# A change to a kernel

A Trainium2 kernel in raw Bass. Each change is traced through the code before it is run; then its result is given, and at the end why.

## The inputs

From the reference program:

~~~python
D_MODEL = 2048
BATCH = 1
SEQ = 256
DEPTH = 1
N_MEM = 256
NORM_EPS = 1e-6
SSD_WIDTH = D_MODEL // 2
SSD_HEAD_DIM = 64
SSD_HEADS = SSD_WIDTH // SSD_HEAD_DIM
SSD_GROUPS = 2
SSD_HEADS_PER_GROUP = SSD_HEADS // SSD_GROUPS
SSD_STATE = 128
SSD_CONV = 4
SSD_CHUNK = 128
SSD_CONV_DIM = SSD_WIDTH + 2 * SSD_GROUPS * SSD_STATE
SSD_IN = SSD_WIDTH + SSD_CONV_DIM + SSD_HEADS
RWKV_WIDTH = D_MODEL - SSD_WIDTH
RWKV_HEAD_DIM = 64
RWKV_HEADS = RWKV_WIDTH // RWKV_HEAD_DIM
RWKV_DECAY_RANK = 96
RWKV_AAA_RANK = 96
RWKV_GATE_RANK = 256
RWKV_IN = 3 * RWKV_WIDTH + RWKV_DECAY_RANK + RWKV_AAA_RANK + RWKV_GATE_RANK
RWKV_LN_EPS = 64e-5
MIX_WIDTH = SSD_WIDTH + RWKV_WIDTH
D_IN = SSD_IN + RWKV_IN
XATTN_HEADS = 4
XATTN_HEAD_DIM = D_MODEL // XATTN_HEADS
D_FF = 4 * D_MODEL
GRID_W = 64
CTX_LEN = 256
D_MIX = D_MODEL
HEAD_DIM = 128
NA_WIDTH = D_MIX // 2
NA_HEADS = NA_WIDTH // HEAD_DIM
NA_KH = 8
NA_KW = 16
FN_WIDTH = D_MIX // 4
FN_GROUPS = 4
HY_ORDER = 2
HY_BANDS = 16
def setup_inputs(seed=0):
    out = dict(first_inputs(seed))
    for name, value in second_inputs(seed + 1).items():
        if name != "x":
            out[name + "_2"] = value
    return out
def setup_inputs(seed=0):
    import zlib
    import numpy as np
    out = dict(_drawn_inputs(seed))
    spreads = {}
    factors = {'norm_mix_g': 2.709,
     'ssd_conv_b': 6.753,
     'ssd_norm_g': 4.999,
     'rwkv_w2': 7.308,
     'rwkv_a0': 4.184,
     'rwkv_k_k': 4.581,
     'rwkv_k_a': 3.123,
     'rwkv_ln_w': 8.0,
     'rwkv_ln_b': 8.0,
     'norm_x_g': 8.0,
     'norm_mem_g': 8.0,
     'norm_ffn_g': 3.398,
     'final_norm_g': 2.852,
     'norm1_g_2': 8.0,
     'norm2_g_2': 21.844,
     'na_rpb_2': 64.0,
     'hy_conv_b_2': 40.078,
     'hy_b1_2': 7.274,
     'hy_b2_2': 8.0,
     'hy_freq_2': 8.0,
     'hy_bias_2': 8.0,
     'mix_norm_g_2': 35.392,
     'ffn_conv_b_2': 24.304,
     'final_norm_g_2': 20.679}
    for name, (base, spread) in spreads.items():
        noise = np.random.default_rng([zlib.crc32(name.encode()), seed]).standard_normal(out[name].shape)
        drawn = base * np.exp(spread * noise) if base else spread * noise
        out[name] = jnp.asarray(drawn.astype(out[name].dtype))
    for name, factor in factors.items():
        out[name] = (out[name] * factor).astype(out[name].dtype)
    return out
~~~

## The kernel

This version passes the check below. Parts that the changes do not touch are left out, as marked.

~~~python
from contextlib import ExitStack
from itertools import accumulate, islice
import concourse.bass as bass
from concourse import mybir
F32 = mybir.dt.float32
F32R = mybir.dt.float32r
ACT = mybir.ActivationFunctionType
ALU = mybir.AluOpType
AX_X = mybir.AxisListType.X
ADD, SUB, MUL, MAX, MIN = ALU.add, ALU.subtract, ALU.mult, ALU.max, ALU.min
P = 128
T = 256
# ... lines 13 to 29 left out
COLS = [("norm_mix_g", 16), ("conv_w", 48), ("conv_b", 12), ("ssd_g", 8), ("ssd_d", 8), ("dt_bias", 1),
# ... lines 31 to 34 left out
        ("hy_b2", 1), ("hy_freq", 1), ("one", 1), ("eps6", 1), ("eps64", 1), ("zero", 1)]
MATS = ["ident", "ones", "bones"]
MATS1 = ["cm", "l1", "t1", "t2", "t4", "t8", "t16", "t32", "strict", "incl"]
def offsets(items):
    out, at = {}, 0
# ... lines 40 to 43 left out
class Count:
    def __init__(self, sem, by):
        self.sem, self.by, self.n, self.points, self.total = sem, by, 0, {}, 0
    def up(self, *points):
        self.n += self.by
        for point in points:
            self.points[point] = self.n
        return self.sem, self.by
    def at(self, *point):
        return self.sem, self.points.get(point[0] if len(point) == 1 else point, self.by)
    def now(self):
        return self.sem, self.n
    def end(self):
        return self.sem, max(self.total, self.by)
# ... lines 58 to 118 left out
def weave(main, extra, per, times=1):
# ... lines 120 to 135 left out
def build(nc, A_, out):
    top = ExitStack()
    with top:
# ... lines 139 to 144 left out
        def scope(side="left"):
# ... lines 146 to 148 left out
        PSUM = top.enter_context(nc.psum_tensor("psum", [P, 8, 512], F32))
# ... lines 150 to 156 left out
        MT = new("mats", [P, len(MATS) * P])
# ... lines 158 to 161 left out
        ident, ones, bones = (MT[:, i * P:(i + 1) * P] for i in range(3))
# ... lines 163 to 194 left out
        rk, new = scope("right")
# ... lines 196 to 218 left out
        LD, CC, IC, KK, RT = (new(n, [P, 4, T]) for n in ("rld", "rc", "ric", "rkk", "rrt"))
        BT, KT, VT, AT = (new(n, [P, 2, 512]) for n in ("rbt", "rkt", "rvt", "rat"))
        LA, MB, MK, XI = (new(n, [P, 2, 512]) for n in ("rla", "rmb", "rmk", "rxt"))
# ... lines 222 to 228 left out
        SQR, RN, KM = (t[:, :, :].rearrange("p a n -> p (a n)").rearrange("p (j t) -> p j t", t=T) for t in (LA, MB, MK))
        B2, K2R = SQR, KM
        G2 = CC[:, :, :].rearrange("p a t -> p (a t)").rearrange("p (k n) -> p k n", k=2)
        M1C = M1[:, 0:len(MATS1) * P].rearrange("p (i t) -> p i t", t=P)
        mask = {n: M1C[:, i, 0:64] for i, n in enumerate(["eye"] + MATS1[1:])}
# ... lines 234 to 236 left out
        xt, new = scope("right")
        XT = new("xt", [P, 16, T])
        r0, new = scope("right")
# ... lines 240 to 254 left out
        r1, new = scope("right")
# ... lines 256 to 302 left out
        GP = new("gp", [P, 4, T + 2])
# ... lines 304 to 308 left out
        def col(name, j=0, rows=P):
            return PK[0:rows, off[name] + j:off[name] + j + 1]
# ... lines 311 to 316 left out
        fn, spt, ssd, mem, rw, mx = (Stage(count, n) for n in ("fnorm", "spec", "ssd", "mem", "rwkv", "mix"))
        res, xat, ctx, ff1, sn = (Stage(count, n) for n in ("res", "xattn", "ctx", "ffn1", "norm2"))
        inn, nat, hyn, fou, mgd, ff2 = (Stage(count, n) for n in ("inner", "na", "hyena", "fourier", "merged", "ffn2"))
# ... lines 320 to 323 left out
        d_xt, d_kx, d_cx, d_ms, d_df, d_fc, d_sp, d_out = (landing(n) for n in ("xt", "kx", "cx", "ms", "df", "fc", "sp", "out"))
# ... lines 325 to 330 left out
        def plan(name, w, k0, kt, spans, by, together=1):
            PL[name] = []
            for group in [spans[:together]] + [[span] for span in spans[together:]]:
                ck = min(CS // group[0][1], 4)
                ids = [[] for _ in group]
                for (c0, n), mine in zip(group, ids):
                    PL[name].append((len(blocks_made), c0, n, mine))
                    blocks_made.append(by)
                for k in range(0, kt, ck):
                    m = min(ck, kt - k)
                    for (c0, n), mine in zip(group, ids):
# ... lines 342 to 370 left out
        made(plan("xo", "xattn_wo", 0, 16, cols(0, 2048, 256), "v", 2))
# ... lines 372 to 394 left out
        def landed(e, i):
            e.wait_ge(w_in[i % NR].sem, 16 * (i // NR + 1))
# ... lines 397 to 481 left out
        def gemm_wide_p(e, blocks, X, need, carry=None, each_k=False):
            for i, bi, ci, g, n, k0, m, ids in in_order(blocks):
# ... lines 484 to 491 left out
                for j, kk in [(j, kk) for kk in range(m) for j in range(nt)] if singly else [(j, kk) for j in range(nt) for kk in range(m)]:
# ... lines 493 to 496 left out
                    e.matmul(both_of(g, j), w_hi[:, kk, s:s + 128], X[:, k, :], start=k == 0, stop=False, skip_group_check=True)
                    x = e.matmul(first_of(g, j), w_lo[:, kk, s:s + 128], X[:, k, 0:T], start=False, stop=last, skip_group_check=True)
# ... lines 499 to 559 left out
        def ada_first_v(e):
            e.wait_ge(*d_mt.at("all"))
            e.reduce_max(CB[:, :], ident.rearrange("p (c r) -> p r c", r=32)[:, 0:2, :], AX_X).then_inc(*ada.v.up("comb"))
# ... lines 563 to 660 left out
        def norm_a(e, s, src, tmp, rs, n_eps, H, gain=None, shift=None, need=None):
            if need:
                need(e)
            e.activation(tmp[:, 0:4, :], src[:, 0:4, :], ACT.Square).then_inc(*s.a.up(("sq", 0)))
            yield
            for g in range(1, 4):
                if g > 1:
                    e.wait_ge(*s.g.at("sum", g - 1))
                e.activation(tmp[:, 4:8, :], src[:, 4 * g:4 * g + 4, :], ACT.Square).then_inc(*s.a.up(("sq", g)))
# ... lines 670 to 724 left out
        def norm_v(e, s, src, tmp, rs, H, L, gain, shift, free=None, gains=None):
# ... lines 726 to 737 left out
            yield from normed_v(e, s, src, tmp, rs, H, L, gain, shift)
        def normed_v(e, s, src, tmp, rs, H, L, gain, shift):
# ... lines 740 to 743 left out
            for g in range(4):
# ... lines 745 to 747 left out
                if shift:
                    x = e.tensor_tensor(t, src[:, 4 * g:4 * g + 4, :], bc(rs, 1, [P, 4, T]), MUL)
                else:
                    for j in range(4):
                        x = e.scalar_tensor_tensor(t[:, j, :], src[:, 4 * g + j, :], gain(4 * g + j), rs, MUL, MUL)
# ... lines 753 to 760 left out
        def sums_a(e, s, src, tmp, rs, rc=None, weight=None):
            e.activation(tmp[:, 0:4, :], src[:, 0:4, :], ACT.Square).then_inc(*s.a.up(("sq", 0)))
            yield weight
            for g in range(1, 4):
                if g > 1:
                    e.wait_ge(*s.g.at("sum", g - 1))
                e.activation(tmp[:, 4:8, :], src[:, 4 * g:4 * g + 4, :], ACT.Square).then_inc(*s.a.up(("sq", g)))
# ... lines 768 to 871 left out
        def spectrum_v(e):
            d = [HD[:, i, :] for i in range(3)]
            yield
            for layer, bias in enumerate(("hy_b1", "hy_b2")):
                e.wait_ge(*spt.p.at("layer", layer))
                e.tensor_scalar(d[0], PSUM[0:64, 6 + layer, 0:T], col(bias, rows=64), col("hy_freq", rows=64), ADD,
# ... lines 878 to 887 left out
                e.tensor_scalar(d[0], d[0], 3.1415925, -3.1415925, MIN, MAX).then_inc(*spt.v.up(("turned", layer)))
# ... lines 889 to 902 left out
        def spectrum_a(e):
            d = [HD[:, i, :] for i in range(3)]
            yield
            for layer in range(2):
                e.wait_ge(*spt.v.at("turned", layer))
# ... lines 908 to 943 left out
        def ssd_v(e):
# ... lines 945 to 956 left out
            e.tensor_scalar(d[0], d[0], col("dt_bias", rows=16), None, ADD).then_inc(*ssd.v.up())
# ... lines 958 to 977 left out
            for c in range(2):
                e.wait_ge(*ssd.p.at("xt", c))
# ... lines 980 to 985 left out
            for c in range(2):
# ... lines 987 to 992 left out
                for b in range(4, 8):
                    h4 = slice(4 * b - 16, 4 * b - 12)
# ... lines 995 to 1039 left out
        def ssd_a(e):
# ... lines 1041 to 1045 left out
            e.activation(d[2][:, 0:1], col("a_log", rows=16), ACT.Exp)
# ... lines 1047 to 1050 left out
            e.activation(d[1], d[1], ACT.Ln, bias=col("one", rows=16)).then_inc(*ssd.a.up("ln"))
# ... lines 1052 to 1058 left out
            for c in range(2):
# ... lines 1060 to 1063 left out
                for b in range(4, 8):
                    h4 = slice(4 * b - 16, 4 * b - 12)
# ... lines 1066 to 1091 left out
        def ssd_p(e):
# ... lines 1093 to 1099 left out
            for c in range(2):
                e.transpose(PSUM[:, 4, 32 * c:32 * c + 16], d[0][:, 128 * c:128 * c + 128], ident[0:16, 0:16])
                x = e.transpose(PSUM[:, 4, 32 * c + 16:32 * c + 32], CSR[:, 128 * c:128 * c + 128], ident[0:16, 0:16])
            x.then_inc(*ssd.p.up("dtt"))
            e.wait_ge(*ssd.a.at("xs", 3))
            for c in range(2):
                for g in range(2):
                    sl = slice(3 + 128 * c, 131 + 128 * c)
# ... lines 1108 to 1110 left out
            for g in range(2):
                x = e.transpose(PSUM[:, 6, g * 128:g * 128 + 128], XB[:, 8 + g, 3:131], ident)
# ... lines 1113 to 1115 left out
            for c in range(2):
# ... lines 1117 to 1120 left out
                for j in range(8):
                    x = e.transpose(PSUM[:, 4 + 2 * c + j // 4, (j % 4) * 128:(j % 4) * 128 + 128],
                                    XB[:, j, 3 + 128 * c:131 + 128 * c], ident)
                x.then_inc(*ssd.p.up(("xt", c)))
# ... lines 1125 to 1161 left out
            for b in range(4, 8):
                for j in (2 * b - 8, 2 * b - 7):
                    for c in range(2):
                        x = e.transpose(PSUM[:, b, (j % 2) * T + 128 * c:(j % 2) * T + 128 * c + 128],
                                        YK[:, c, 128 * j:128 * j + 128], ident)
                x.then_inc(*ssd.p.up(("yt", b)))
            yield
            for g in range(2):
                yield
                e.wait_ge(*ssd.a.at("zsq", g))
                for i in range(4):
                    x = e.matmul(PSUM[:, 4 + g, 0:T], ones, ZZ[:, 4 * g + i, :], start=i == 0, stop=i == 3)
                x.then_inc(*ssd.p.up(("ss", g)))
                yield
        def row(j):
            return (j + 2) % 28
        def UU(a, b):
            return RK[:, row(a):row(a) + b - a, 1:T + 1]
        def U(j):
            return RK[:, row(j), 1:T + 1]
        def two(b):
            return PSUM[:, b:b + 2, :].rearrange("p b (j t) -> p (b j) t", t=T)
        def flat(t):
            return t.rearrange("p a t -> p (a t)")
        LEVELS = (2, 4, 8, 16, 32)
        def m8(n):
            return bc(mask[n], 1, [P, 8, 64])
        def m24(n):
            return bc(bc(mask[n], 1, [P, 4, 64]), 1, [P, 2, 4, 64])
        def by8(t):
            return t.rearrange("p (h t) -> p h t", t=64)
        def by24(t):
# ... lines 1194 to 1199 stand in the diff
                self.key, self.b0, self.b1 = (hf, tq), 4 + 2 * tq, 5 + 2 * tq
                self.LT, self.LV = flat(KK[:, :, :])[:, c], flat(IC[:, :, :])[:, c]
                self.X = flat(RK[:, row(8 + 4 * hf):row(8 + 4 * hf) + 4, :])[:, c]
                self.Z, self.ML, self.XT = X4[:, tq, :], X4[:, 2 + tq, :], XI[:, tq, :]
                self.LA, self.MB, self.MK = LA[:, tq, :], MB[:, tq, :], MK[:, tq, :]
                self.A, self.B, self.K, self.V = AT[:, tq, :], BT[:, tq, :], KT[:, tq, :], VT[:, tq, :]
                self.W, self.Q, self.G, self.C = self.Z, self.ML, self.X, self.A
        def load_w2(e, hf):
            c = slice(512 * hf, 512 * hf + 512)
            e.dma_start(BT[0:96, 0, :], A_["rw2"][:, c]).then_inc(*d_w2.up())
            e.dma_start(KT[0:96, 0, :], A_["ra2"][:, c]).then_inc(*d_w2.up(("half", hf)))
        def mixing_g(e):
            e.tensor_tensor(M1C[:, 1:10, 0:64], M1C[:, 1:10, 0:64], M1C[:, 1:10, 64:128], ADD).then_inc(*rw.g.up())
            e.tensor_tensor(M1C[:, 0, 0:64], ident[:, 0:64], ident[:, 64:128], ADD).then_inc(*rw.g.up("masks"))
            for n in range(14):
                e.wait_ge(*ev_v.at("rwkv", 2 * n + 1))
                if n > 2:
                    e.wait_ge(*rw.v.at("mix", n - 3))
                e.tensor_tensor(RING[n % 3], RK[:, row(2 * n):row(2 * n) + 2, 0:T], UU(2 * n, 2 * n + 2), SUB).then_inc(*rw.g.up(("shift", n)))
        def half_g(e, hf):
            c0, p0 = 512 * hf, 4 * hf
            rr, kq = UU(p0, p0 + 4), UU(8 + p0, 12 + p0)
            pce = bc(PCE[:, :, :], 3, [P, 4, 4, 64])
            yield
            yield 0.5
            yield
# ... lines 1226 to 1237 left out
            e.tensor_tensor(IC[:, :, :], IC[:, :, :], KK[:, :, :], MUL).then_inc(*rw.g.up(("ick", hf)))
            yield
            e.wait_ge(*rw.v.at("b", hf))
            e.tensor_tensor(B2.rearrange("p j (n t) -> p j n t", t=64), IC[:, :, :].rearrange("p j (n t) -> p j n t", t=64), pce,
                            MUL).then_inc(*rw.g.up(("b2", hf)))
            e.wait_ge(*rw.v.at("kt", hf))
            e.tensor_tensor(K2R.rearrange("p j (n t) -> p j n t", t=64), CC[:, :, :].rearrange("p j (n t) -> p j n t", t=64), pce,
# ... lines 1245 to 1249 left out
            e.wait_ge(*rw.p.at("mk", hf, 1))
            e.dma_start(G2, A_["rg2"].rearrange("(k p) n -> p k n", p=P)[:, :, c0:c0 + 512]).then_inc(*d_g2.up(("half", hf)))
# ... lines 1252 to 1257 left out
            if hf:
                e.wait_ge(*rw.p.at("s3", 1))
                e.dma_start(XT[:, :, :], A_["x"]).then_inc(*d_xt.up("all"))
            yield f"half{hf}"
        def pair_g(e, hf, tq):
# ... lines 1263 to 1267 left out
            e.tensor_tensor(by8(t.ML), by8(t.LT), m8("t2"), MUL).then_inc(*rw.g.up(("ml", *t.key, 2)))
# ... lines 1269 to 1271 left out
            for s in LEVELS:
                yield 0.5
                if s < 32:
                    e.wait_ge(*rw.p.at("z", *t.key, s))
                    e.tensor_tensor(by8(t.ML), by8(t.LT), m8(f"t{2 * s}"), MUL).then_inc(*rw.g.up(("ml", *t.key, 2 * s)))
                yield 0.5
            e.tensor_tensor(EP[:, tq, :].rearrange("p (j c) -> p j c", c=64), bc(mask["eye"], 1, [P, 4, 64]),
# ... lines 1279 to 1291 left out
        def half_v(e, hf):
# ... lines 1293 to 1299 left out
            e.tensor_scalar(LD[:, :, :], LD[:, :, :], -0.6065306597126334, None, MUL).then_inc(*rw.v.up())
            e.wait_ge(*rw.v.now())
            for j in range(4):
                x = e.tensor_tensor_scan(CC[:, j, :], rm64, LD[:, j, :], 0.0, MUL, ADD)
# ... lines 1304 to 1306 left out
            e.tensor_tensor(LD[:, :, :], CC[:, :, :], LD[:, :, :], SUB).then_inc(*rw.v.up(("cum", hf)))
# ... lines 1308 to 1313 left out
            e.tensor_copy(PCE[:, :, :], RT[:, :, 63::64]).then_inc(*rw.v.up(("pce", hf)))
            yield 0.5
            e.wait_ge(*rw.v.at("pce", hf))
            e.tensor_tensor(RT[:, :, :], RT[:, :, :], rr, MUL).then_inc(*rw.v.up(("rt", hf)))
# ... lines 1318 to 1327 left out
            e.scalar_tensor_tensor(LD[:, :, :], LD[:, :, :], -1.0, KK[:, :, :], MUL, MUL).then_inc(*rw.v.up(("al", hf)))
# ... lines 1329 to 1331 left out
            e.tensor_tensor(IC[:, :, :], IC[:, :, :], CC[:, :, :], MUL).then_inc(*rw.v.up(("b", hf)))
            e.tensor_tensor(CC[:, :, :], CC[:, :, :], kq, MUL).then_inc(*rw.v.up(("kt", hf)))
# ... lines 1334 to 1344 left out
            e.wait_ge(*rw.p.at("y2", hf, 3))
            chunk_sum(e, 3, 5, hf)
            yield
            e.wait_ge(*rw.p.at("mu", hf))
            e.scalar_tensor_tensor(LD[:, :, :], two(4), -1.0 / 64, LD[:, :, :], MUL, ADD).then_inc(*rw.v.up(("centred", hf)))
            yield
            e.wait_ge(*rw.a.at("sd", hf))
            e.reciprocal(IC[:, :, :], IC[:, :, :]).then_inc(*rw.v.up())
            e.wait_ge(*rw.v.now())
            e.tensor_tensor(LD[:, :, :], LD[:, :, :], IC[:, :, :], MUL).then_inc(*rw.v.up(("normed", hf)))
            yield
            e.wait_ge(*rw.a.at("ln", hf))
            e.tensor_tensor(rr, rr, LD[:, :, :], ADD).then_inc(*rw.v.up())
            e.wait_ge(*rw.v.now())
            e.wait_ge(*rw.p.at("gate", hf))
            e.tensor_tensor(rr, rr, two(4), MUL).then_inc(*rw.v.up(("out", hf)))
            yield f"half{hf}"
        def chunk_sum(e, n, bank, hf):
            y = LD[:, :, 64 * n:64 * n + 64]
            e.wait_ge(*rw.a.at("y1", hf, n // 2))
            e.tensor_tensor(y, y, PSUM[:, bank, 0:T].rearrange("p (j t) -> p j t", t=64), ADD).then_inc(*rw.v.up(("y", hf, n)))
        def pair_v(e, hf, tq):
            t = Pair(hf, tq)
            yield 0.5
            yield 0.5
            e.wait_ge(*rw.g.at("masks"))
# ... lines 1371 to 1393 stand in the diff
                e.tensor_tensor(t.XT, t.XT, PSUM[:, t.b0, :], ADD).then_inc(*rw.v.up(("xt", *t.key, s)))
# ... lines 1395 to 1402 stand in the diff
            e.wait_ge(*rw.g.at("ep", *t.key))
            e.tensor_tensor(t.G[:, 0:T], PSUM[:, 4 + 2 * tq + cl, 0:T], EP[:, tq, :], ADD).then_inc(*rw.v.up(("g", *t.key)))
            for c in (0, 1) if tq else (1,):
                r = RT[:, :, 128 * tq + 64 * c:128 * tq + 64 * c + 64]
                x = e.tensor_tensor(r, r, PSUM[:, 4 + 2 * tq + c, T:512].rearrange("p (j t) -> p j t", t=64), ADD)
            x.then_inc(*rw.v.up(("ym", *t.key)))
            yield 0.5
            yield 0.5
        def mixing_a(e):
            e.wait_ge(*rw.v.at("mix", 13))
            e.activation(TW[:, :], RK[0:96, row(24), 1:T + 1], ACT.Tanh)
            e.activation(UU(26, 28), UU(26, 28), ACT.Sigmoid).then_inc(*rw.a.up("tw"))
        def half_a(e, hf):
            p0 = 4 * hf
            yield
            e.wait_ge(*rw.p.at("w2", hf))
            for j in range(4):
                x = e.activation(LD[:, j, :], two(4)[:, j, :], ACT.Sigmoid, bias=col("w0", p0 + j))
            x.then_inc(*rw.a.up(("ld", hf)))
            yield 0.5
            e.wait_ge(*rw.p.at("a2", hf))
            for j in range(4):
                x = e.activation(IC[:, j, :], two(6)[:, j, :], ACT.Sigmoid, bias=col("a0", p0 + j))
            x.then_inc(*rw.a.up(("ic", hf)))
            yield
            e.wait_ge(*rw.v.at("mix", 13))
# ... lines 1429 to 1436 left out
            for j in range(4):
                x = e.activation(KM[:, j, :], IC[:, j, :], ACT.Identity, scale=col("k_a", p0 + j), bias=OK[:, p0 + j:p0 + j + 1])
# ... lines 1439 to 1441 left out
            e.activation(LD[:, :, :], LD[:, :, :], ACT.Exp).then_inc(*rw.a.up(("eld", hf)))
            yield 0.5
            e.activation(RT[:, :, :], CC[:, :, :], ACT.Exp).then_inc(*rw.a.up(("rt", hf)))
            e.activation(CC[:, :, :], CC[:, :, :], ACT.Exp, scale=-1.0).then_inc(*rw.a.up(("ec", hf)))
# ... lines 1446 to 1462 left out
            e.activation(KK[:, :, :], LD[:, :, :], ACT.Square).then_inc(*rw.a.up(("vsq", hf)))
            yield
            e.wait_ge(*rw.p.at("var", hf))
            e.activation(IC[:, :, :], two(6), ACT.Sqrt, bias=col("eps64"), scale=1.0 / 64).then_inc(*rw.a.up(("sd", hf)))
            e.wait_ge(*rw.v.at("normed", hf))
            for j in range(4):
                x = e.activation(LD[:, j, :], LD[:, j, :], ACT.Identity, scale=col("ln_w", p0 + j), bias=col("ln_b", p0 + j))
            x.then_inc(*rw.a.up(("ln", hf)))
            yield
            yield f"half{hf}"
        def pair_a(e, hf, tq):
            t = Pair(hf, tq)
            e.wait_ge(*rw.p.at("at", *t.key))
            e.activation(t.A, PSUM[:, t.b0, :], ACT.Copy)
            e.wait_ge(*rw.p.at("vt", *t.key))
            e.activation(t.V, PSUM[:, t.b1, :], ACT.Copy).then_inc(*rw.a.up(("vt", *t.key)))
            yield 0.5
            e.wait_ge(*rw.p.at("bt", *t.key))
            e.activation(t.B, PSUM[:, t.b0, :], ACT.Copy)
            e.wait_ge(*rw.p.at("kt", *t.key))
            e.activation(t.K, PSUM[:, t.b1, :], ACT.Copy).then_inc(*rw.a.up(("kt", *t.key)))
            yield 0.5
            e.wait_ge(*rw.p.at("x", *t.key))
            e.activation(by24(t.LT), both_banks(tq, 0), ACT.Copy).then_inc(*rw.a.up(("lt", *t.key)))
            yield 0.5
            yield 0.5
# ... lines 1489 to 1499 stand in the diff
            e.activation(t.C.rearrange("p (b n) -> p b n", b=2), PSUM[:, t.b0:t.b0 + 2, 0:T], ACT.Copy).then_inc(*rw.a.up(("c", *t.key)))
            e.activation(LD[:, :, 128 * tq:128 * tq + 128].rearrange("p j (b t) -> p b j t", b=2), both_banks(tq, 1),
                         ACT.Copy).then_inc(*rw.a.up(("y1", *t.key)))
            yield 0.5
        def half_p(e, hf):
            p0 = 4 * hf
            yield
            e.wait_ge(*d_w2.at("half", hf))
            e.wait_ge(*rw.a.at("tw"))
            e.wait_ge(*rw.v.at("mix", 13))
            if hf:
                e.wait_ge(*rw.v.at("out", 0))
            for j in range(4):
                x = e.matmul(two(4)[:, j, :], BT[0:96, 0, 128 * j:128 * j + 128], TW[:, :], start=True, stop=True)
            x.then_inc(*rw.p.up(("w2", hf)))
            for j in range(4):
                x = e.matmul(two(6)[:, j, :], KT[0:96, 0, 128 * j:128 * j + 128], RK[0:96, row(25), 1:T + 1], start=True, stop=True)
            x.then_inc(*rw.p.up(("a2", hf)))
            yield 0.5
            yield
            yield 0.5
            yield 0.5
            yield
            e.wait_ge(*rw.a.at("sq", hf))
            for j in range(4):
# ... lines 1525 to 1541 left out
            for n, key in ((1, "s2"), (2, "s3")):
                if n == 1:
                    e.wait_ge(*rw.a.at("y1", hf, 1))
                    e.wait_ge(*rw.v.at("ym", hf, 1))
                else:
                    e.wait_ge(*rw.v.at("s2", hf))
                for h in range(8):
                    q, j = h % 2, h // 2
                    x = e.matmul(PSUM[64 * q:64 * q + 64, 2 + 2 * n, 64 * j:64 * j + 64], cell(pairs[n // 2].G, q, 64 * j),
                                 cell(states[n], q, 64 * j), start=True, stop=True)
                x.then_inc(*rw.p.up((key, hf)))
                with_state(e, hf, n, 3 + 2 * n, states[n])
                yield
            e.wait_ge(*rw.v.at("s3", hf))
            e.wait_ge(*rw.v.at("y", hf, 1))
            with_state(e, hf, 3, 5, states[3])
            yield
            e.wait_ge(*rw.v.at("y", hf, 3))
            for j in range(4):
                x = e.matmul(two(4)[:, j, :], bones, LD[:, j, :], start=True, stop=True)
            x.then_inc(*rw.p.up(("mu", hf)))
            yield
            e.wait_ge(*rw.a.at("vsq", hf))
            for j in range(4):
                x = e.matmul(two(6)[:, j, :], bones, KK[:, j, :], start=True, stop=True)
            x.then_inc(*rw.p.up(("var", hf)))
            yield
            e.wait_ge(*d_g2.at("half", hf))
            for j in range(4):
                for k in range(2):
                    x = e.matmul(two(4)[:, j, :], G2[:, k, 128 * j:128 * j + 128], U(26 + k), start=k == 0, stop=k == 1)
            x.then_inc(*rw.p.up(("gate", hf)))
# ... lines 1574 to 1581 stand in the diff
                x = e.matmul(PSUM[64 * q:64 * q + 64, bank, 64 * j:64 * j + 64], cell(state, q, 64 * j),
                             RT[64 * q:64 * q + 64, j, 64 * n:64 * n + 64], start=True, stop=True)
            x.then_inc(*rw.p.up(("y2", hf, n)))
        def pair_p(e, hf, tq):
            t = Pair(hf, tq)
# ... lines 1587 to 1609 stand in the diff
                    for h in range(8):
                        q, j = h % 2, h // 2
                        for c in chunks_of:
                            x = e.matmul(PSUM[64 * q:64 * q + 64, b0 + c, T * half + 64 * j:T * half + 64 * j + 64],
                                         cell(left, c, left_at(h)), cell(right, c, right_at(h)), stop=n == len(terms) - 1,
                                         start=len(terms) == 1 or half == 0 and n == 0 and j == 0, skip_group_check=True)
                return x
            natural = lambda h: 64 * h
# ... lines 1618 to 1624 stand in the diff
            e.wait_ge(*rw.g.at("b2", hf))
            turned(b0, B2, "bt")
            e.wait_ge(*rw.g.at("k2", hf))
            turned(b1, K2R, "kt")
            yield 0.5
            e.wait_ge(*rw.a.at("kt", *key))
            inner(0, IC, LD)
            inner(1, LD, IC).then_inc(*rw.p.up(("x", *key)))
            yield 0.5
            e.wait_ge(*rw.a.at("lt", *key))
            e.wait_ge(*rw.v.at("xm", *key))
            inner(0, CC, LD)
# ... lines 1637 to 1674 stand in the diff
        def xk_evac_v(e, g, q, t, what):
            e.wait_ge(*mm.at("tile", g, q))
            if t > 3:
                e.wait_ge(*d_stg[t % 4].at("kx", t - 4))
            e.tensor_tensor(stage(t), tile_of(g, q), RS2, MUL).then_inc(*ev_v.up((what, g), ("kx", t)))
        def xk_store_a(e, t):
            e.wait_ge(*ev_v.at("kx", t))
            e.dma_start(KXD[:, t, :], stage(t)).then_inc(*d_stg[t % 4].up(("kx", t)))
        def xv_evac_a(e, g, r, bi, n, what):
            u = 2 * bi + r
            e.wait_ge(*mm.at("tile", g, r))
            e.wait_ge(*(d_stg[u % 4].at("vx", u - 4) if u > 3 else d_stg[u].at("kx", 12 + u)))
            e.activation(stage(u), tok_tile(g, r, n), ACT.Copy, scale=RC2[:, 2 * r:2 * r + 1]).then_inc(*ev_a.up((what, g)))
            e.wait_ge(*ev_a.now())
            e.dma_start(VXD[:, r, n * bi:n * bi + n], stage(u)).then_inc(*d_stg[u % 4].up(("vx", u), "all"))
        def mixed_of(g):
            return YS[:, 4 * g:4 * g + 4, :] if g < 2 else UU(4 * g - 8, 4 * g - 4)
        def mix_a(e, g):
            e.wait_ge(*mm.at("chunk", PL["xv"][-1][3][g][0]))
            if g > 1:
                e.wait_ge(*rw.v.at("out", g - 2))
            e.activation(HH[:, 4 * g:4 * g + 4, :], mixed_of(g), ACT.Copy).then_inc(*mx.a.up(("hi", g)))
        def mix_v(e, g):
            e.wait_ge(*mx.a.at("hi", g))
            e.tensor_tensor(HL[:, 4 * g:4 * g + 4, :], mixed_of(g), HH[:, 4 * g:4 * g + 4, :].bitcast(F32), SUB).then_inc(*mx.v.up(("lo", g)))
        def add_v(e, name, g, q, t, what, scale=None):
            e.wait_ge(*mm.at("tile", g, q))
            for n, half in enumerate((second_of(g, q), first_of(g, q))):
                if n:
                    e.wait_ge(*ev_v.now())
                if scale is None:
                    x = e.tensor_tensor(XT[:, t, :], half, XT[:, t, :], ADD)
                else:
                    x = e.scalar_tensor_tensor(XT[:, t, :], half, scale(t), XT[:, t, :], MUL, ADD)
                x.then_inc(*(ev_v.up((what, g), ("x", name, t)) if n else ev_v.up()))
        def first_part_v(e, g, q, t, what):
            e.wait_ge(*mm.at("tile", g, q))
            e.scalar_tensor_tensor(XT[:, t, :], tile_of(g, q), MOD[:, 32 + t, 0:1], XT[:, t, :], MUL, ADD).then_inc(*ev_v.up((what, g)))
        def squares_a(e, name, t, acc, sq, key, gain=None):
# ... lines 1714 to 1716 left out
            e.activation(acc if t == 0 else sq[:, t % 2, :], XT[:, t, :], ACT.Square,
# ... lines 1718 to 1724 left out
        def operand_a(e, name, t, gain):
            e.activation(GH[:, t, :], XT[:, t, :], ACT.Copy, scale=col(gain, t)).then_inc(*res.a.up(("hi", name, t)))
        def operand_v(e, name, t, gain):
            e.wait_ge(*res.a.at("hi", name, t))
            e.scalar_tensor_tensor(GL[:, t, :], XT[:, t, :], col(gain, t), GH[:, t, :].bitcast(F32), MUL,
# ... lines 1730 to 1733 left out
        def factor_p(e, name, acc, bank=4, key="acc"):
# ... lines 1735 to 1749 left out
        def xhead_p(e, hd):
# ... lines 1751 to 1763 left out
            for st in range(2):
# ... lines 1765 to 1767 left out
                for m in range(2):
                    x = e.transpose(PSUM[:, 4 + st, 128 * m:128 * m + 128], p[:, 128 * m:128 * m + 128], ident)
# ... lines 1770 to 1838 left out
        def up_evac_v(e, i, g, q, t, what):
# ... lines 1840 to 1842 left out
            if i == 0 and t == 0:
                e.wait_ge(*res.v.at("rs", "xo"))
            e.wait_ge(*ev_v.now())
            e.scalar_tensor_tensor(r, r, 0.0, RS[:, 0, :], MAX, MUL).then_inc(*ev_v.up(("up", i, t)))
# ... lines 1847 to 1855 left out
        def up_post_a(e, i, t):
            r = RB[:, t % 4, :]
            if t == 0:
                product_done(e, f"dn{i - 1}" if i else "xo")
# ... lines 1860 to 1892 left out
        def inner_v(e):
# ... lines 1894 to 1909 left out
            yield from normed_v(e, inn, XT, TM, RS[:, 1, :], GH, GL, None, True)
            for j in range(16):
                x = e.scalar_tensor_tensor(XT[:, j, :], XT[:, j, :], col("final_g", j), rx, MUL, MUL)
# ... lines 1913 to 1915 left out
        def k2_evac_a(e, half, g, q, t, what):
            e.wait_ge(*mm.at("tile", g, q))
            e.activation(K2[:, t, T * half:T * half + T], tile_of(g, q), ACT.Copy).then_inc(*ev_a.up((what, g), ("k2", half)))
        def v2_evac_a(e, half, g, r, bi, n, what):
            e.wait_ge(*mm.at("tile", g, r))
            e.activation(V2[:, 2 * half + r, n * bi:n * bi + n], tok_tile(g, r, n), ACT.Copy).then_inc(*ev_a.up((what, g), ("v2", half)))
# ... lines 1922 to 1944 left out
        def na_p(e, h):
# ... lines 1946 to 1958 left out
            for u in (2 * h, 2 * h + 1):
# ... lines 1960 to 1963 left out
                for k in range(4):
                    x = e.transpose(PSUM[:, 5, 128 * k:128 * k + 128], p[:, 128 * k:128 * k + 128], ident)
# ... lines 1966 to 2167 left out
        def hyena_p(e):
            yield from idle(4)
            for o in range(2):
# ... lines 2171 to 2174 left out
                for tq in range(2):
                    for j in range(4):
                        x = e.transpose(PSUM[:, 4 + tq, 128 * j:128 * j + 128], HY[:, j, 1 + 128 * tq:129 + 128 * tq], ident)
# ... lines 2178 to 2219 left out
        def second_v(e, lo_to):
            i0 = PL["ga0"][0][3][0][0]
            def one(j):
                e.scalar_tensor_tensor(TMA[:, j, :], XT[:, j, :], gain2(j), RSA[:, 0, :], MUL, MUL).then_inc(*sn.v.up(("t", j)))
# ... lines 2224 to 2227 left out
            def four(g):
                if g > 1:
                    e.wait_ge(*(sn.v.at("lo1", 3) if g == 2 else sn.v.at("lo", g - 2)))
                e.tensor_tensor(tmp2(g), XT[:, 4 * g:4 * g + 4, :], bc(RSA[:, 0, :], 1, [P, 4, T]), MUL).then_inc(*sn.v.up(("scaled", g)))
# ... lines 2232 to 2238 left out
            one(0)
            one(1)
            low_one(0)
            one(2)
            low_one(1)
            one(3)
# ... lines 2245 to 2273 left out
        def gate_post_v(e, i, t):
            gt = 11 * i + t
            b = CV[:, t % 2, :]
            src = GP[:, t % 4, :]
# ... lines 2278 to 2281 left out
            e.tensor_scalar(b, src[:, 2:T + 2], col("ff_cw", 88 + gt), None, MUL).then_inc(*ff2.v.up())
            e.wait_ge(*ff2.v.now())
            e.scalar_tensor_tensor(b, src[:, 1:T + 1], col("ff_cw", 44 + gt), b, MUL, ADD).then_inc(*ff2.v.up())
            e.wait_ge(*ff2.v.now())
            e.scalar_tensor_tensor(b, src[:, 0:T], col("ff_cw", gt), b, MUL, ADD).then_inc(*ff2.v.up(("conv", gt)))
# ... lines 2287 to 2317 left out
        def sync(e):
# ... lines 2319 to 2326 left out
            for j in range(3, 16, 4):
                e.wait_ge(*sn.v.at("final", j))
                e.dma_start(out[:, j - 3:j + 1, :], XT[:, j - 3:j + 1, :]).then_inc(*d_out.up())
            e.wait_ge(*d_out.end())
        def tensor(e):
# ... lines 2332 to 2342 left out
            side.beside(weave(gemm_tok_p(e, PL["xv"], [(HH, HL, slice(0, 128)), (HH, HL, slice(128, 256))], lambda e, k: None),
# ... lines 2344 to 2357 left out
            side.beside(gemm_wide_p(e, PL["xo"][0:2], HX, lambda e, k: e.wait_ge(*xat.v.at("o", 4 * (k // 4) + 3))), 2.0)
            side.rest()
            for _ in gemm_wide_p(e, PL["xo"][2:], HX, lambda e, k: None):
                pass
            side = Side(idle(6), norm_p(e, ctx, TM, lambda e: e.wait_ge(*res.a.at("rt", "xo"))))
            extra = mod_p(e, "ada2", ACM, WA)
            for i in range(4):
# ... lines 2365 to 2367 left out
                side.beside(weave(gemm_wide_p(e, PL[f"up{i}"], GX, lambda e, k: None if i else e.wait_ge(*res.v.at("lo", "xo", k)),
                                              (lambda e, ci: ci == 3 and factor_p(e, "xo", ACC[:, :])) if i == 0 else None),
# ... lines 2370 to 2383 left out
            made(weave(gemm_tok_p(e, PL["v2c"], [(CH, CL, slice(0, 128)), (CH, CL, slice(128, 256))], lambda e, k: None), extra, WC))
            made(weave(gemm_p(e, PL["k2x"], [(GH, GL)], lambda e, k: e.wait_ge(*inn.v.at("lo", k // 4))), extra, WC))
            made(weave(gemm_tok_p(e, PL["v2x"], [(GH, GL, slice(0, 128)), (GH, GL, slice(128, 256))], lambda e, k: None), extra, WC))
# ... lines 2387 to 2419 left out
        def vector(e):
# ... lines 2421 to 2457 left out
            side.beside(stream(e, lo_to, 2, PL["xo"][0:2], lambda e, g, q, t, what: add_v(e, "xo", g, q, t, what)), 2.0)
            side.rest()
            product_done(e, "xq")
            def xo_first(e, ci):
                if ci < 4:
                    operand_v(e, "xo", ci, "norm_ffn_g")
            for _ in stream(e, lo_to, 2, PL["xo"][2:], lambda e, g, q, t, what: add_v(e, "xo", g, q, 4 + t, what),
                            lambda e, t: operand_v(e, "xo", 4 + t, "norm_ffn_g"), xo_first):
                pass
            def xo_carry(e, ci):
                if ci < 2:
                    operand_v(e, "xo", 14 + ci, "norm_ffn_g")
                if ci == 3:
                    factor_v(e, "xo", RS[:, 0, :])
# ... lines 2472 to 2532 left out
            for j in range(16):
                x = e.scalar_tensor_tensor(XT[:, j, :], XT[:, j, :], col("final_g2", j), RSA[:, 0, :], MUL, MUL)
                if j % 4 == 3:
                    x.then_inc(*sn.v.up(("final", j)))
        def scalar(e):
# ... lines 2538 to 2576 left out
            side.beside(stream(e, hi_to, 3, PL["xo"][0:2]), 2.0)
            side.rest()
            product_done(e, "xq")
            for _ in stream(e, hi_to, 3, PL["xo"][2:], None, lambda e, t: next_a(e, "xo", 4 + t, "norm_ffn_g"),
                            lambda e, ci: ci < 4 and next_a(e, "xo", ci, "norm_ffn_g")):
                pass
            def xo_carry(e, ci):
                if ci < 2:
                    next_a(e, "xo", 14 + ci, "norm_ffn_g")
                if ci == 3:
                    factor_a(e, "xo", RS[:, 0, :])
# ... lines 2588 to 2659 left out
        def gpsimd(e):
# ... lines 2661 to 2690 left out
            for t in range(16):
                squares_g(e, "xo", t, ACC[:, :], SQ2, "acc")
# ... lines 2693 to 2739 left out
def _layout(inp):
# ... lines 2741 to 2755 left out
    one = np.ones((128, 1), f)
    parts = {
# ... lines 2758 to 2767 left out
        "hy_b2": padded(a["hy_b2_2"]), "hy_freq": padded(a["hy_freq_2"]), "one": one, "eps6": one * f(1e-6),
        "eps64": one * f(64e-5), "zero": np.zeros((128, 1), f),
# ... lines 2770 to 2773 left out
    d["mats"] = np.concatenate([np.eye(128), np.ones((128, 128)), (r // 64 == c // 64)], axis=1).astype(f)
    def level(t, u, s):
        return (t // (2 * s) == u // (2 * s)) & (t // s % 2 == 1) & (u // s % 2 == 0)
    same = r // 64 == c // 64
# ... lines 2778 to 2782 left out
    d["sel"] = np.repeat(np.eye(16), 128, axis=1).astype(f)
# ... lines 2784 to 2789 left out
    th = np.pi * np.outer(t, 2 * k + 1) / 512.0
# ... lines 2791 to 2795 left out
    cl, sl = np.cos(w * (np.outer(t, t) % 256)), np.sin(w * (np.outer(t, t) % 256))
    q = np.arange(128)
    cd, sd = (fn(2 * np.pi / 128 * (np.outer(q, q) % 128)) for fn in (np.cos, np.sin))
# ... lines 2799 to 2813 left out
    row, cc = t // 64, t % 64
# ... lines 2815 to 2838 left out
~~~

## The check

Each version is built for the chip and then run in the instruction-level simulator with its race detector on. The run must end, and the outputs must be finite and agree with the reference within bounds. A version can fail by a data race, a semaphore race, a deadlock, NaN or inf, wrong values, a read of memory that it has not written, or a refusal by the build. The simulator fills memory that was never written with NaN and refuses most reads of bytes that still belong to an earlier tile.

## Change 1, to the kernel above

~~~diff
--- before.py
+++ after.py
@@ -1194,6 +1194,8 @@
             return t.rearrange("p (b j t) -> p b j t", b=2, t=64)
         def both_banks(tq, half):
             return PSUM[:, 4 + 2 * tq:6 + 2 * tq, T * half:T * half + T].rearrange("p b (j t) -> p b j t", t=64)
+        def both_parities(t, half):
+            return PSUM[:, t.b0:t.b0 + 2, T * half:T * half + T].rearrange("p b (q r) -> p b q r", q=2)
         class Pair:
             def __init__(self, hf, tq):
                 c = slice(512 * tq, 512 * tq + 512)
@@ -1371,23 +1373,20 @@
             e.wait_ge(*rw.p.at("x", *t.key))
             e.wait_ge(*rw.a.at("lt", *t.key))
             e.tensor_tensor(by24(t.X), both_banks(tq, 1), m24("l1"), MUL).then_inc(*rw.v.up(("xm", *t.key)))
-            e.tensor_tensor(by8(t.XT), by8(t.LT), m8("t1"), MUL).then_inc(*rw.v.up())
-            e.wait_ge(rw.v.sem, rw.v.n - 1)
+            e.wait_ge(*rw.v.now())
             e.tensor_tensor(by8(t.X), by8(t.X), m8("eye"), ADD).then_inc(*rw.v.up(("x", *t.key, 1)))
-            e.wait_ge(rw.v.sem, rw.v.n - 1)
-            e.tensor_tensor(by8(t.XT), by8(t.XT), m8("eye"), ADD).then_inc(*rw.v.up(("xt", *t.key, 1)))
             yield 0.5
             e.wait_ge(*rw.p.at("mb", *t.key))
             e.tensor_tensor(by24(t.LA), both_banks(tq, 0), m24("strict"), MUL).then_inc(*rw.v.up(("la", *t.key)))
             e.tensor_tensor(by24(t.MB), both_banks(tq, 1), m24("incl"), MUL).then_inc(*rw.v.up(("mb", *t.key)))
             yield 0.5
             e.wait_ge(*rw.p.at("mk", *t.key))
+            e.tensor_tensor(by24(t.XT), both_banks(tq, 1), m24("t1"), MUL).then_inc(*rw.v.up())
             e.tensor_tensor(by24(t.MK), both_banks(tq, 0), m24("incl"), MUL).then_inc(*rw.v.up(("mk", *t.key)))
+            e.wait_ge(rw.v.sem, rw.v.n - 1)
+            e.tensor_tensor(by8(t.XT), by8(t.XT), m8("eye"), ADD).then_inc(*rw.v.up(("xt", *t.key, 1)))
             yield 0.5
             for s in LEVELS:
-                if s == 2:
-                    e.wait_ge(*rw.p.at("lv", *t.key))
-                    e.tensor_copy(t.LV, PSUM[:, t.b1, :]).then_inc(*rw.v.up(("lv", *t.key)))
                 yield 0.5
                 e.wait_ge(*rw.p.at("zx", *t.key, s))
                 e.wait_ge(*rw.v.at("xt", *t.key, s // 2))
@@ -1395,8 +1394,6 @@
                 if s < 32:
                     e.tensor_tensor(t.X, t.X, PSUM[:, t.b1, :], ADD).then_inc(*rw.v.up(("x", *t.key, s)))
                 yield 0.5
-            e.wait_ge(*rw.p.at("w", *t.key))
-            e.tensor_copy(t.W, PSUM[:, t.b1, :]).then_inc(*rw.v.up(("w", *t.key)))
             yield 0.5
             cl = 1 - tq
             e.wait_ge(*rw.p.at("ym", *t.key))
@@ -1489,11 +1486,14 @@
             yield 0.5
             for s in LEVELS:
                 e.wait_ge(*rw.p.at("z", *t.key, s))
-                e.activation(t.Z, PSUM[:, t.b0, :], ACT.Copy).then_inc(*rw.a.up(("z", *t.key, s)))
+                e.activation(crossed(t.Z), both_parities(t, 0), ACT.Copy).then_inc(*rw.a.up(("z", *t.key, s)))
+                if s == 2:
+                    e.activation(crossed(t.LV), both_parities(t, 1), ACT.Copy).then_inc(*rw.a.up(("lv", *t.key)))
                 yield 0.5
                 yield 0.5
-            e.wait_ge(*rw.p.at("q", *t.key))
-            e.activation(t.Q, PSUM[:, t.b0, :], ACT.Copy).then_inc(*rw.a.up(("q", *t.key)))
+            e.wait_ge(*rw.p.at("qw", *t.key))
+            e.activation(crossed(t.Q), both_parities(t, 0), ACT.Copy)
+            e.activation(crossed(t.W), both_parities(t, 1), ACT.Copy).then_inc(*rw.a.up(("qw", *t.key)))
             yield 0.5
             yield 0.5
             e.wait_ge(*rw.p.at("y1", *t.key))
@@ -1574,8 +1574,11 @@
             yield f"half{hf}"
         def cell(t, r, c):
             return t[64 * r:64 * r + 64, c:c + 64]
+        ORDER = (0, 2, 1, 3)
         def slot(h):
-            return 256 * (h % 2) + 64 * (h // 2)
+            return 256 * (h % 2) + 64 * ORDER[h // 2]
+        def crossed(t):
+            return t.rearrange("p (q b r) -> p b q r", q=2, b=2)
         def with_state(e, hf, n, bank, state):
             for h in range(8):
                 q, j = h % 2, h // 2
@@ -1587,23 +1590,44 @@
             key, b0, b1 = t.key, t.b0, t.b1
             tsl = slice(128 * tq, 128 * tq + 128)
             vv = UU(16 + 4 * hf, 20 + 4 * hf)
-            def turned(b, src, name):
+            def turned(b, src, name, swapped=False):
                 for j in range(4):
-                    x = e.transpose(PSUM[:, b, 128 * j:128 * j + 128], src[:, j, tsl], ident)
+                    if swapped and j % 2:
+                        for c in range(2):
+                            ts = slice(128 * tq + 64 * c, 128 * tq + 64 * c + 64)
+                            x = e.matmul(PSUM[64 - 64 * c:128 - 64 * c, b, 128 * j:128 * j + 128], src[:, j, ts], ident, start=True,
+                                         stop=True)
+                    else:
+                        x = e.transpose(PSUM[:, b, 128 * j:128 * j + 128], src[:, j, tsl], ident)
                 x.then_inc(*rw.p.up((name, *key)))
-            def inner(half, left, right):
+            def inner(half, left, right, swapped=False):
                 for h in range(8):
                     q, j = h % 2, h // 2
+                    at = T * half + 64 * ORDER[j]
                     for c in range(2):
                         ts = slice(128 * tq + 64 * c, 128 * tq + 64 * c + 64)
-                        x = e.matmul(PSUM[64 * c:64 * c + 64, b0 + q, T * half + 64 * j:T * half + 64 * j + 64],
+                        o = 1 - c if swapped and j % 2 else c
+                        x = e.matmul(PSUM[64 * o:64 * o + 64, b0 + q, at:at + 64],
                                      left[64 * q:64 * q + 64, j, ts], right[64 * q:64 * q + 64, j, ts], start=True, stop=True)
                 return x
-            def within(b, left, left_at, right, right_at, out_at):
-                for h in range(8):
-                    for c in range(2):
-                        x = e.matmul(PSUM[64 * c:64 * c + 64, b, out_at(h):out_at(h) + 64], cell(left, c, left_at(h)),
-                                     cell(right, c, right_at(h)), start=True, stop=True)
+            def one(b, h, c, left, left_at, right, right_at, at, rows, out):
+                r, o = (c ^ rows, c ^ out) if h // 2 % 2 else (c, c)
+                return e.matmul(PSUM[64 * o:64 * o + 64, b, at:at + 64], cell(left, r, left_at(h)), cell(right, r, right_at(h)),
+                                start=True, stop=True)
+            def by_parity(half, left, left_at, right, right_at, rows, out):
+                for i in range(4):
+                    for b, j in ((0, i // 2 * 2), (1, i // 2 * 2 + 1)):
+                        q = i % 2
+                        for c in range(2):
+                            x = one(b0 + b, 2 * j + q, c, left, left_at, right, right_at, T * half + 128 * q + 64 * (j // 2), rows, out)
+                return x
+            def step_xt(h):
+                for c in range(2):
+                    x = one(b0, h, c, t.Z, slot, t.XT, slot, slot(h), 1, 1)
+                return x
+            def step_x(h):
+                for c in range(2):
+                    x = one(b1, h, c, t.XT, slot, t.Z, slot, slot(h), 1, 0)
                 return x
             def outer(half, terms, chunks_of):
                 for n, (left, left_at, right, right_at) in enumerate(terms):
@@ -1618,7 +1642,7 @@
             if tq == 1:
                 e.wait_ge(*rw.v.at("bo", hf))
             e.wait_ge(*rw.v.at("al", hf))
-            turned(b0, LD, "at")
+            turned(b0, LD, "at", True)
             turned(b1, vv, "vt")
             yield 0.5
             e.wait_ge(*rw.a.at("vt", *key))
@@ -1637,38 +1661,49 @@
             inner(1, IC, RT).then_inc(*rw.p.up(("mb", *key)))
             yield 0.5
             e.wait_ge(*rw.v.at("mb", *key))
-            inner(0, CC, RT).then_inc(*rw.p.up(("mk", *key)))
+            inner(0, CC, RT)
+            inner(1, IC, LD, True).then_inc(*rw.p.up(("mk", *key)))
             yield 0.5
             for s in LEVELS:
                 e.wait_ge(*rw.g.at("ml", *key, s))
                 e.wait_ge(*rw.v.at("x", *key, s // 2))
                 if s == 2:
                     e.wait_ge(*rw.v.at("mk", *key))
-                within(b0, t.ML, slot, t.X, slot, slot).then_inc(*rw.p.up(("z", *key, s)))
+                x = by_parity(0, t.ML, slot, t.X, slot, 0, 1)
                 if s == 2:
-                    within(b1, t.LA, slot, t.V, natural, natural).then_inc(*rw.p.up(("lv", *key)))
+                    x = by_parity(1, t.LA, slot, t.V, natural, 0, 1)
+                x.then_inc(*rw.p.up(("z", *key, s)))
                 yield 0.5
                 e.wait_ge(*rw.a.at("z", *key, s))
                 e.wait_ge(*rw.v.at("xt", *key, s // 2))
                 if s == 2:
-                    e.wait_ge(*rw.v.at("lv", *key))
-                x = within(b0, t.Z, slot, t.XT, slot, slot)
+                    e.wait_ge(*rw.a.at("lv", *key))
                 if s < 32:
-                    x = within(b1, t.XT, slot, t.Z, slot, slot)
+                    for ha, hb in zip((0, 1, 4, 5), (2, 3, 6, 7)):
+                        step_xt(ha)
+                        x = step_x(hb)
+                    x.then_inc(*rw.p.up(("xo", *key, s)))
+                    for h in (2, 3, 6, 7):
+                        step_xt(h)
+                    e.wait_ge(*rw.p.at("xo", *key, s))
+                    for h in (0, 1, 4, 5):
+                        x = step_x(h)
+                else:
+                    for h in range(8):
+                        x = step_xt(h)
                 x.then_inc(*rw.p.up(("zx", *key, s)))
                 yield 0.5
             e.wait_ge(*rw.v.at("xt", *key, 32))
-            within(b0, t.XT, slot, t.A, natural, natural).then_inc(*rw.p.up(("q", *key)))
-            within(b1, t.XT, slot, t.LV, natural, natural).then_inc(*rw.p.up(("w", *key)))
-            yield 0.5
-            e.wait_ge(*rw.a.at("q", *key))
-            e.wait_ge(*rw.v.at("w", *key))
-            outer(0, [(t.Q, natural, t.B, natural)], (1 - tq,))
-            outer(1, [(t.Q, natural, t.MB, slot)], (0, 1) if tq else (1,)).then_inc(*rw.p.up(("ym", *key)))
+            by_parity(0, t.XT, slot, t.A, natural, 1, 0)
+            by_parity(1, t.XT, slot, t.LV, slot, 1, 0).then_inc(*rw.p.up(("qw", *key)))
+            yield 0.5
+            e.wait_ge(*rw.a.at("qw", *key))
+            outer(0, [(t.Q, slot, t.B, natural)], (1 - tq,))
+            outer(1, [(t.Q, slot, t.MB, slot)], (0, 1) if tq else (1,)).then_inc(*rw.p.up(("ym", *key)))
             yield 0.5
             e.wait_ge(*rw.v.at("ym", *key))
-            outer(0, [(t.B, natural, t.W, natural), (t.K, natural, t.V, natural)], (0, 1)).then_inc(*rw.p.up(("c", *key)))
-            outer(1, [(t.W, natural, t.MB, slot), (t.V, natural, t.MK, slot)], (0, 1)).then_inc(*rw.p.up(("y1", *key)))
+            outer(0, [(t.B, natural, t.W, slot), (t.K, natural, t.V, natural)], (0, 1)).then_inc(*rw.p.up(("c", *key)))
+            outer(1, [(t.W, slot, t.MB, slot), (t.V, natural, t.MK, slot)], (0, 1)).then_inc(*rw.p.up(("y1", *key)))
             yield 0.5
         def stage(u):
             return STG[:, u % 4 // 2, T * (u % 2):T * (u % 2) + T]
~~~

### Trace

1. The hunks, in order.
- `both_parities(t, half)`: a view [P, b=2, q=2, r=128] of banks `b0`, `b1` (4, 5 for tq 0; 6, 7 for tq 1).
- `pair_v`: `t.XT` is now built from PSUM half 1 after `p mk`. The `lv` and `w` copies go, with their waits on `p lv` and `p w`.
- `pair_a`: Z, LV, Q and W are copied from both banks through `crossed`; new points `a lv`, `a qw`.
- `slot` uses `ORDER = (0, 2, 1, 3)`; `crossed` is new.
- `turned` and `inner` gain `swapped`; `within` gives way to `one`, `by_parity`, `step_xt`, `step_x`.
- `turned(b0, LD, "at", True)`.
- `inner(1, IC, LD, True)` joins the `mk` stage; the level loop gains the PE point `xo`; `q` and `w` merge into `qw`; Q and W are read by `slot`.

2. Do the column layouts agree? `slot(h) = 256q + 64*ORDER[j]` gives offsets 0, 128, 64, 192 for j = 0..3. `inner` writes bank `b0+q` at `T*half + 64*ORDER[j]`, and `by24` copies bank q, column x to 256q + x, so LT, X, LA, MB, MK and XT sit at `slot`. `by_parity` writes bank `b0 + j%2`, column `128q + 64*(j//2)`. `crossed` maps (b, q, r) to 256q + 128b + r. For j=1, q=0: 128. For j=2, q=1: 256 + 64 = 320 = slot(5). For j=3, q=1: 256 + 128 + 64 = 448 = slot(7). The trips i = 0..3 give (q, j) = (0; 0,1), (1; 0,1), (0; 2,3), (1; 2,3): all 8 heads, all 256 columns of the half, both partition halves. No unwritten PSUM is copied.

3. Do the partition swaps agree? For even j, `one` takes (r, o) = (c, c). For odd j:
- XT: `o = 1 - c` in `inner`, swapped. It is `IC`ᵀ`LD` times `t1`, the product that formed LT. `mixing_g` folds columns 64:128 onto 0:64; `eye` is then equal in both halves, and `level` has a period of at most 64. The lines that assemble `t1` are left out.
- Z = MLᵀX: rows 0, out 1; natural in, swapped out.
- `step_xt`: rows 1, out 1; Z and XT swapped, and the sum goes into the swapped XT.
- `step_x`: rows 1, out 0; added to the natural X.
- LV = LAᵀV: rows 0, out 1, stored at `slot`, and read as `t.LV, slot`.
- A: chunk c goes to partitions `64 - 64*c`, swapped; columns 128j + 64q = `natural(h)`.
- Q = XTᵀA and W = XTᵀLV: rows 1, out 0, natural, stored at `slot`; all four `outer` calls now read them with `slot`.
Every reader meets the half it expects.

4. Are the new operands legal? The swapped `turned` matmul has stationary `src[:, j, ts]` [128, 64], moving `ident` [128, 128], and an F32 output [64, 128] starting at partition 64 or 0; it equals the transpose of the chunk. Each new matmul has `start=True, stop=True`, and no `outer` group is open in its bank while it runs, so clearing the written-bits of a bank harms no open group. The ScalarE copies have free steps 512, 128, 1; the Trainium skill, SBUF — State Buffer, states that a PSUM read with a later step of one 2 KiB row reaches the next bank of the same partition. `crossed` and `ORDER` are bound in `build` before any engine body calls them. No tensor is added.

5. Do two row tiles write one bank and quadrant unordered? The Trainium skill, PSUM — Partial Sum Buffer, names that a collision.
- `by_parity`: `b0` holds even j only (r = o); `b1` holds odd j only (r = 1 − o, both for flags 0,1 and for 1,0). Each quadrant has one row tile, in both halves.
- `step_xt` into `b0`: r = o for every h.
- `step_x` into `b1`: h = 2, 3, 6, 7 have r = 1 − o; h = 0, 1, 4, 5 have r = o. The first set ends with `then_inc(("xo", *key, s))`, and `e.wait_ge(*rw.p.at("xo", *key, s))` precedes the second. The Trainium skill, TensorE: Matmul & The Clock Gate, states that matmuls end in program order, so the increment on `step_x(7)` covers 2, 3 and 6.
- `inner(..., True)`: bank `b0+q` is fed from row tile q alone.
The `xo` wait names an increment already issued on the same queue, so it can be met.

6. Cross-engine use of the banks, stage by stage.
- `mk`: PE waits `v mb`, which counts past `la`, then writes both halves. VectorE waits `p mk`, reads half 1 (count n+1), then half 0 (`mk`, n+2). `wait_ge(rw.v.sem, rw.v.n - 1)` is n+1, the XT product, before the `eye` add.
- s = 2: PE waits `v mk`, past both reads. `p z` now sits on the last LV matmul. ScalarE reads both banks twice; PE waits `a z` and `a lv` before the steps, and `v xt 1`.
- s = 4..16: VectorE reads `b0` (`xt`) then `b1` (`x`) after `zx`; PE waits `v x, s//2`, the higher count, before writing both banks.
- s = 32: PE waits `v x 16`, then `a z 32`; `step_xt` fills `b0`; `v xt 32` precedes the Q and W matmuls. The last reader of `b1` was the `z 32` copy, already waited for.
- `qw`: the increment is on the second copy, attached to an engine instruction on the ScalarE queue that the PSUM page calls strict FIFO. PE waits for it before `outer`.
No stage leaves a bank with two engines.

7. SBUF aliases. W = Z and Q = ML are written after `p qw`, which follows the last PE reads of Z and ML. GpSimd rewrites ML after `p z, s`, which still follows the ML reads. `xm` followed by `wait_ge(*rw.v.now())` orders the `eye` add on X. `g b2` is waited for by PE long before `p z`, so the GpSimd read of IC precedes the LV write.

8. The moved read of IC. `t.LV` of pair 0 is `flat(IC)[:, 0:512]`, rows j = 0, 1 at all 256 tokens, written after `p z (hf, 0, 2)`. Pair 1 reads `IC[:, j, 128:256]`, formerly last in the `mb` stage, now one stage later in `mk`. Can pair 0's LV copy overtake it? Counting `yield 0.5`, `mk` is stage 4 and `z 2` is stage 5. With plain alternation PE issues pair 0 stage 4, pair 1 stage 4, pair 0 stage 5, and `p z` covers the read. With pair 0 a whole stage further ahead it would not. The lines that interleave the pairs are left out. The printed generators have identical yields for both values of tq.

9. Removed points: `p lv`, `p q`, `p w`, `v lv`, `v w`, `a q`. `Count.at` falls back to the value `by` for an unknown point, so a stale name would weaken a wait silently. No printed line still names one; parts of `pair_g` and `half_*` are left out. The yields per engine are unchanged, and every new wait points to an earlier stage of the same pair, so no cycle forms.

10. Weighing. Layouts, swaps, row tiles and bank hand-overs all close on printed lines, except that the lines that assemble `t1` are left out. The riskiest new access is the later PE read of IC in `inner(1, IC, LD, True)` against the ScalarE write of `t.LV`; `e.wait_ge(*rw.p.at("z", *t.key, s))` closes it within a pair, and across pairs under alternation. Next is the mixed `step_x` into `b1`, closed by the `xo` wait. The version should pass; a failure would most likely be a data race.

Verdict before the run: it passes the check (chance of passing: 75 in 100).

### Result

The version passed the check. It also gave the right result on a Trainium2 chip.

## Why change 1 passed

A near version failed with a data race:

~~~text
PsumBankConflict: PSUM bank conflict (core 0): PE WRITE(psum) and the earlier PE WRITE(psum) both use PSUM bank 5, partitions 0-31, and nothing orders them: the earlier instruction is PE instruction #3227 and engine PE is only synchronized with PE instructions through #3148. PSUM collision: two Tensor Engine matmuls from different row tiles (stationary operands at SBUF partitions 64 and 0, tiling mode 64x64) write the same PSUM bank quadrant (partitions 0-63 and 0-63) without ordering. The PE array runs different row tiles of one tiling mode concurrently; on trn2 this is NRT error 1004 (PSUM_COLLISION) at 4 or more fp32 columns per matmul and silently wrong sums at 1-2 columns.
[cut]
~~~

From that version to this one:

~~~diff
--- before.py
+++ after.py
@@ -1682,7 +1682,9 @@
                     for ha, hb in zip((0, 1, 4, 5), (2, 3, 6, 7)):
                         step_xt(ha)
-                        step_x(hb)
+                        x = step_x(hb)
+                    x.then_inc(*rw.p.up(("xo", *key, s)))
                     for h in (2, 3, 6, 7):
                         step_xt(h)
+                    e.wait_ge(*rw.p.at("xo", *key, s))
                     for h in (0, 1, 4, 5):
                         x = step_x(h)
~~~

The weakest place is bank `b1` during the level steps. `step_x` calls `one` with rows 1 and out 0, so for heads with odd `h // 2` (2, 3, 6, 7) output half o is fed from row tile 1 − o, while for heads 0, 1, 4, 5 it is fed from row tile o. Each quadrant of `b1` is thus written from SBUF partitions 64 and from partitions 0. The rule comes from the message and from the PSUM page cited in step 5: writes from different row tiles of one tiling mode into one bank and quadrant collide unless ordered.

The near version lacked that order. Its message names bank 5, which is `b1` for tq 0, and stationary partitions 64 and 0 onto partitions 0-63. The earlier write is likely a `step_x(hb)` with c = 0, which takes r = 1, o = 0; the later is likely `step_x(0)` with c = 0. The passing version adds `x.then_inc(*rw.p.up(("xo", *key, s)))` on the last matmul of the first set and `e.wait_ge(*rw.p.at("xo", *key, s))` before `for h in (0, 1, 4, 5)`.

Elsewhere no such wait is needed: `by_parity` sends even j to `b0` and odd j to `b1`, and `step_xt` keeps r = o. The chip run gave the right result.

The trace in hindsight. Step 5 decided it: it split `step_x` into the heads with r = 1 − o and those with r = o, and named the `xo` increment and wait, the lines that the near version lacked. One clause of step 9 is false as written: not every new wait points to an earlier stage. The `xo` wait, the two VectorE waits on its own count and the ScalarE wait on `p qw` name increments of the same stage. The conclusion that no cycle forms still holds. Step 10 ranked this risk second, behind the later read of `IC`. Step 8 rested on the left-out lines that interleave the pairs; the pass shows the read of `IC` ordered before the `t.LV` write. Step 3 rested on the left-out assembly of `t1`, and step 9 on left-out parts of `pair_g` and `half_*`; the right values settle the first, the clean run leaves no sign of a stale point name.

To carry over. When a change swaps partition halves between a matmul's operands and its output, list for each PSUM bank and quadrant the row tile of every matmul that writes it. Where two row tiles of one tiling mode meet, look for what orders them: an increment on the last matmul of the first set and a PE wait before the second, or, for example, an explicit drain of PE between them.
